# A change to a kernel

A Trainium2 kernel in raw Bass. Each change is traced through the code before it is run; then its result is given, and at the end why.

## The inputs

From the reference program:

~~~python
D_MODEL = 1024
BATCH = 1
SEQ = 256
DEPTH = 2
D_CONV_A = 512
CONV_A_WIDTH = 3
D_CONV_B = 512
CONV_B_WIDTH = 31
N_HEADS = 16
HEAD_DIM = 64
D_ATTN = N_HEADS * HEAD_DIM
BLOCK_Q = 128
N_GROUPS = 4
EXPERTS_PER_GROUP = 8
N_EXPERTS = N_GROUPS * EXPERTS_PER_GROUP
TOP_K = 2
D_EXPERT = 512
ROW_CHUNK = 256
LN_EPS = 1e-5
DEEPNORM_ALPHA = (2 * DEPTH) ** 0.25
DEEPNORM_BETA = (8 * DEPTH) ** -0.25
N_EVEN = (DEPTH + 1) // 2
N_ODD = DEPTH // 2
D_IN_EVEN = 3 * D_CONV_A + 2 * D_CONV_B
D_MIX_EVEN = D_CONV_A + D_CONV_B
RMS_EPS = 1e-6
ROPE_THETA = 500000.0
SSD_HEAD_DIM = 64
SSD_D_INNER = D_MODEL
SSD_HEADS = SSD_D_INNER // SSD_HEAD_DIM
SSD_GROUPS = 4
SSD_D_STATE = 128
SSD_CONV = 4
SSD_CHUNK = 256
SSD_CONV_DIM = SSD_D_INNER + 2 * SSD_GROUPS * SSD_D_STATE
DIL_PAIRS = ((128, 1), (512, 4), (2048, 16))
DIL_HEAD_DIM = 64
DIL_HEADS_PER_GROUP = 8
DIL_HEADS = DIL_HEADS_PER_GROUP * len(DIL_PAIRS)
DIL_QKV = DIL_HEADS * DIL_HEAD_DIM
MOBA_HEAD_DIM = 64
def setup_inputs(seed=0):
    out = dict(first_inputs(seed))
    for name, value in second_inputs(seed + 1).items():
        if name != "x":
            out[name + "_2"] = value
    return out
def setup_inputs(seed=0):
    import zlib
    import numpy as np
    out = dict(_drawn_inputs(seed))
    spreads = {}
    factors = {'even_conv_b_bias': 3.97,
     'even_norm_b_b': 7.411,
     'router_group_b': 8.0,
     'router_expert_b': 6.291,
     'even_conv_b_2': 6.188,
     'even_q_norm_2': 8.0,
     'even_k_norm_2': 8.0,
     'odd_norm_w_2': 5.751,
     'odd_q_norm_2': 8.0,
     'odd_k_norm_2': 8.0}
    for name, (base, spread) in spreads.items():
        noise = np.random.default_rng([zlib.crc32(name.encode()), seed]).standard_normal(out[name].shape)
        drawn = base * np.exp(spread * noise) if base else spread * noise
        out[name] = jnp.asarray(drawn.astype(out[name].dtype))
    for name, factor in factors.items():
        out[name] = (out[name] * factor).astype(out[name].dtype)
    return out
~~~

## The kernel

This version passes the check below. Parts that the changes do not touch are left out, as marked.

~~~python
from contextlib import ExitStack
import numpy as np
import concourse.bass as bass
from concourse import mybir
F32 = mybir.dt.float32
I32 = mybir.dt.int32
ALU = mybir.AluOpType
ACT = mybir.ActivationFunctionType
AX = mybir.AxisListType.X
P = 128
TOK = 256
D = 1024
KT = D // P
ALPHA = 4 ** 0.25
LN_EPS, RMS_EPS = 1e-5, 1e-6
NEG = -1e30
EXPERTS, GROUPS, PER_GROUP = 32, 4, 8
QUAD = 4
# ... lines 19 to 24 stand in the diff
SB_PAIRS = SB_HEADS // 2
SSD_HEADS = 16
CONV_A, CONV_B = 3, 31
DIAG_TAPS = 7
VECTOR_TAPS = CONV_B - DIAG_TAPS
# ... lines 30 to 36 left out
STAGE_CHUNKS = [7, QUAD_CHUNKS * QUADS, 8, QUAD_CHUNKS * QUADS, 19, 10]
BASE = [sum(STAGE_CHUNKS[:n]) for n in range(len(STAGE_CHUNKS))]
CONV, MOE0, STICK, MOE1, SSD, MOBA = range(6)
TURNS = ["x0", "x1", "x2", "x3", "h4", "qk0", "y4", "qk1", "qk2", "h5", "qk3", "qk4"]
TURN = {name: n for n, name in enumerate(TURNS)}
def layout(items):
    at, out = 0, {}
# ... lines 44 to 57 left out
def constants():
# ... lines 59 to 61 left out
    def put(name, value, at=0):
        a, b = CONST[name]
        value = np.asarray(value, np.float32)
        c[:, a + at:a + at + value.shape[-1]] = value
    put("ident", row == col)
    put("alpha", (row == col) * np.float32(ALPHA))
    put("upto", row <= col)
    put("ones", np.ones((P, P)))
# ... lines 70 to 76 stand in the diff
        out = []
        for t, s in ((0, 0), (1, 0), (1, 1)):
# ... lines 79 to 96 left out
def build(nc, a, out, first=0, last=5):
# ... lines 98 to 100 left out
    turn = {n: k for k, n in enumerate(turns)}
    base, at = {}, 0
    for n in on:
        base[n] = at
# ... lines 105 to 109 left out
    with ctx:
# ... lines 111 to 113 left out
        def sem(name):
            if name not in sems:
                sems[name] = ctx.enter_context(nc.semaphore(name))
            return sems[name]
# ... lines 118 to 125 left out
        ps = ctx.enter_context(nc.psum_tensor("ps", [P, 8, 512], F32))
        def bank(b):
            return ps[:, b, :]
        def C(name):
            return con[:, CONST[name][0]:CONST[name][1]]
# ... lines 131 to 140 left out
        ident, ones = C("ident"), C("ones")
        x = x_w[:, :].rearrange("p (t c) -> p t c", t=2)
        xT = xT_w.rearrange("p (k t) -> p k t", k=KT)
        lnr = ln_w.rearrange("p (r c) -> p r c", r=2)
# ... lines 145 to 151 left out
        mv = sm(4, "p (t s) -> p t s", t=2)
        rstd = sm(2, "p (t s) -> p t s", t=2)
        lg = sm(72, "p (t n) -> p t n", t=2)
        gm = sm(2, "p (t n) -> p t n", t=2)
        ge = sm(8, "p (t n) -> p t n", t=2)
        gate = sm(2, "p (t n) -> p t n", t=2)
        g1h = sm(8, "p (t n) -> p t n", t=2)
        tie4 = sm(8, "p (t n) -> p t n", t=2)
        picked = sm(64, "p (t g j) -> p t g j", t=2, g=4)
        el = sm(16, "p (t n) -> p t n", t=2)
        tie8 = sm(16, "p (t n) -> p t n", t=2)
        top = sm(4, "p (n t o) -> p n t o", n=2, t=2)
# ... lines 164 to 168 left out
        s32 = sm(64, "p (t n) -> p t n", t=2)
        wt32 = sm(64, "p (t n) -> p t n", t=2)
        rankm = sm(72, "p (t n) -> p t n", t=2)
        cnt_f = sm(1)
        ge_m = sm(8, "p (t n) -> p t n", t=2)
        gap, gidx = sm(2), sm(2)
        cnt_i = sb("cnt_i", 1, I32)
        root_w = sb("root_w", 3 * TOK)
        x_in = sem("x_in")
        const_in = sem("const_in")
        ln_in = sem("ln_in")
        w_in = [sem(f"w_in{s}") for s in range(RING)]
        chunk_done = sem("chunk_done")
        transposed = sem("transposed")
        moved_T = sem("moved_T")
        x_ready = [sem(f"x_ready{t}") for t in range(2)]
        tile_out = sem("tile_out")
# ... lines 186 to 189 left out
        def wait_x(eng, stage, tiles=(0, 1)):
            for t in tiles:
                if stage == first:
                    eng.wait_ge(x_in, 32)
                else:
                    eng.wait_ge(x_ready[t], stage - first)
        def out_no(stage):
            return sum(n not in (MOE0, MOE1) for n in on if n <= stage)
# ... lines 198 to 200 left out
            def add(self, ins):
                ins.then_inc(self.sem, 1)
                self.n += 1
# ... lines 204 to 208 left out
            def run(self, ins):
                self.add(ins)
                self.settle()
# ... lines 212 to 222 left out
        r = Region()
        pick = r(2 * P, "p (t e s) -> p t e s", t=2, e=QUAD)
# ... lines 225 to 230 stand in the diff
        extra = [w.rearrange("p (k n) -> p k n", k=4) for w in extra_words]
        pick_w = root_w[:, 0:2 * P].rearrange("p (t e s) -> p t e s", t=2, e=QUAD)
        back = root_w[:, 2 * P:2 * P + TOK]
# ... lines 234 to 254 left out
        def sq_words(n):
            at = 0 if n == 0 and SSD in on else 4096
            return arena[:, at:at + D]
        def rope_words(n):
            at = D + (0 if n == 0 and SSD in on else 4096)
# ... lines 260 to 271 left out
        at_h = at_qk
# ... lines 273 to 281 left out
        def layer_no(stage):
            return sum(s in on for s in (MOE0, MOE1) if s <= stage)
# ... lines 284 to 295 left out
        def _(sp):
            sp.dma_start(con[:, 0:P], a["constants"][:, 0:P]).then_inc(x_in, 16)
            sp.dma_start(x, a["x"][0].rearrange("(t p) c -> p t c", p=P)).then_inc(x_in, 16)
            def load(g, src):
                if seq[g] >= RING:
                    sp.wait_ge(chunk_done, in_ring[seq[g] - RING] + 1)
                sp.dma_start(slots[slot(g)], src).then_inc(w_in[slot(g)], 16)
# ... lines 303 to 306 left out
            def experts(stage, layer):
                b0 = base[stage]
                for j in range(QUAD_CHUNKS):
                    if j not in EXTRA:
# ... lines 311 to 318 stand in the diff
                        .then_inc(sem("m_spare_in" if j == SPARE else "m_extra_in"), 16)
                for j in range(QUAD_CHUNKS):
                    load(b0 + QUAD_CHUNKS + j, expert_chunk(layer, 1, j))
                with sp.Fori(2, QUADS) as i:
                    for j in range(QUAD_CHUNKS):
                        b = slot(b0 + QUAD_CHUNKS + j)
                        sp.wait_ge(chunk_done, i * QUAD_CHUNKS + (b0 + j - RING + 1))
                        sp.dma_start(slots[b], expert_chunk(layer, i, j))\
                            .then_inc(w_in[b], 16)
                sp.wait_ge(sem("m_counted"), layer + 1)
                n = sp.value_load(cnt_i[0:1, :], min_val=0, max_val=TOK)
                more_chunk = sem(f"m{layer}_more_chunk")
                with sp.If(n > SLOTS):
                    sp.wait_ge(chunk_done, b0 + QUAD_CHUNKS * QUADS)
                    with sp.Fori(0, ROUNDS - 1) as rnd:
                        with sp.If(n - rnd * SLOTS > SLOTS):
                            with sp.Fori(0, QUADS) as i:
                                for j in range(QUAD_CHUNKS):
                                    if j % RING == 0:
                                        sp.wait_ge(more_chunk, rnd * (QUAD_CHUNKS * QUADS)
# ... lines 339 to 360 left out
        def _(pool):
            step = Steps(pool, "pool_step")
            def rotate(grp, gains):
                mul = ALU.mult
                for w in range(2):
# ... lines 366 to 384 left out
                    x1, x2 = qk[:, :, :, 0:8], qk[:, :, :, 8:16]
                    cos, sin = (C(n).rearrange("p (t j) -> p t j", t=2).unsqueeze(2)
                                .broadcast_to([P, 2, 8, 8]) for n in ("cos", "sin"))
                    part = rope_words(grp)
# ... lines 389 to 396 left out
            for n, stage in enumerate(on):
                if stage <= MOE1:
                    kind = "ffn" if stage % 2 else "mix"
                    if n:
                        for t in range(2):
                            pool.wait_ge(x_ready[t], n)
                    if kind == "ffn":
                        pool.wait_ge(chunk_done, base[stage] + SPARE + 1)
                    for k, v in enumerate((a[f"ln_{kind}_g"], a[f"ln_{kind}_b"])):
                        pool.dma_start(lnr[:, k, :], v[stage // 2:stage // 2 + 1, :]
                                       .broadcast_to([P, D])).then_inc(ln_in, 16)
                if stage == STICK:
                    for pr in range(SB_PAIRS):
                        sp = sk_sp[:, pr % 2]
                        pool.wait_ge(sem("sk_sp"), pr + 1)
# ... lines 412 to 423 stand in the diff
                    pool.wait_ge(sem("ss_y_taken"), 1)
                    for t in range(2):
                        pool.tensor_tensor(ss_y[:, t], ss_y[:, t], ss_z[:, t], ALU.mult)\
# ... lines 427 to 429 left out
                    pool.tensor_tensor(y4, y4, ss_ss.unsqueeze(2).broadcast_to([P, 8, 256]),
                                       ALU.mult).then_inc(sem("ss_y"), 1)
                    rotate(1, gains)
                    rotate(2, gains)
                if stage == MOBA:
                    rotate(g_no(3), gains)
# ... lines 436 to 453 stand in the diff
                for m in range(4):
                    o = ps[:, b0 + m // 2, (m % 2) * TOK:(m % 2 + 1) * TOK]
                    for k in range(KT):
                        ins = pe.matmul(o, w[:, k, m * P:(m + 1) * P], xT[:, k, :],
                                        start=(k == 0), stop=(k == KT - 1))
                ins.then_inc(chunk_done, 1)
            def tokens(g, b0):
# ... lines 461 to 466 left out
                ins.then_inc(chunk_done, 1)
# ... lines 468 to 472 left out
            def output_tile(g0, n_chunks, mixT, scale, c, t, seeded=False):
# ... lines 474 to 485 left out
                if t == 1:
                    ins.then_inc(chunk_done, 1)
                elif c == n_chunks - 1:
                    ins.then_inc(tile_out, 1)
            def output(g0, n_chunks, mixT, scale, first_chunk=0, before=lambda c, t: None):
                for c in range(first_chunk, n_chunks):
                    for t in range(2):
                        before(c, t)
# ... lines 494 to 500 stand in the diff
                pe.wait_ge(const_in, 32)
# ... lines 502 to 509 left out
                for m in range(4):
                    o = ps[:, 6 + m // 2, (m % 2) * TOK:(m % 2 + 1) * TOK]
                    for k in range(DIAG_TAPS):
                        at = VECTOR_TAPS + k
# ... lines 514 to 532 left out
            def moe_round(tag, rnd, chunk, arrived, peeled, place):
                def s(name):
                    return sem(f"{tag}_{name}")
                def gather(half):
                    for k in range(4):
                        for t in range(2):
                            kk = 4 * half + k
                            ins = pe.matmul(ps[:, 6 + half, k * P:(k + 1) * P],
                                            x[:, t, kk * P:(kk + 1) * P],
                                            pick[:, t].rearrange("p e s -> p (e s)"),
                                            start=(t == 0), stop=(t == 1))
# ... lines 544 to 557 stand in the diff
                                for q in range(QUAD):
                                    ins = pe.matmul(
                                        ps[q * SLOTS:(q + 1) * SLOTS, 4 + e % 2, 0:TOK]
# ... lines 561 to 566 left out
                            ins.then_inc(chunk, 1)
                    def turn_hidden(e):
# ... lines 569 to 575 stand in the diff
                            turn_hidden(e - 1)
                    pe.wait_ge(s("weighted"), i + (n2 + 1))
                    pe.wait_ge(s("hidden_turned"), i * QUAD + (n2 * QUAD + QUAD - 1))
                    for t in range(2):
                        ins = pe.transpose(ps[:, 4, t * P:(t + 1) * P],
# ... lines 581 to 590 stand in the diff
                        w = chunk_at(2 * QUAD + k)
                        for n in range(2):
                            for e in range(QUAD):
# ... lines 594 to 598 left out
                        ins.then_inc(chunk, 1)
                    pe.wait_ge(s("yg_moved"), i * 2 + (n2 * 2 + 2))
                    pe.wait_ge(s("back_moved"), i + (n2 + 1))
                    for t in range(2):
                        for n in range(2):
# ... lines 604 to 631 stand in the diff
                        g = b0 + QUAD_CHUNKS + j
                        eng.wait_ge(w_in[slot(g)], i * (16 * QUAD_CHUNKS // RING)
                                    + 16 * (seq[g] // RING + 1 - QUAD_CHUNKS // RING))
                    elif j in EXTRA:
                        if j == EXTRA[0]:
                            eng.wait_ge(sem("m_extra_in"), 16 * (len(EXTRA) - 1) * (layer + 1))
                        elif j == SPARE:
                            eng.wait_ge(sem("m_spare_in"), 16 * (layer + 1))
                    else:
                        arrive(eng, b0 + j)
# ... lines 642 to 644 left out
                pe.wait_ge(sem("m_counted"), layer + 1)
                n = pe.value_load(cnt_i[0:1, :], min_val=0, max_val=TOK)
                with pe.If(n > SLOTS):
                    pe.sem_inc(sem(f"m{layer}_more_chunk"), 1)
                    with pe.Fori(0, ROUNDS - 1) as rnd:
                        with pe.If(n - rnd * SLOTS > SLOTS):
                            def more(eng, i, j):
                                if j % RING == 0:
                                    eng.wait_ge(sem(f"m{layer}_more_in"),
                                                rnd * (16 * QUAD_CHUNKS * QUADS)
                                                + i * (16 * QUAD_CHUNKS) + 16 * (j + RING))
                            moe_round(f"m{layer}_more", rnd, sem(f"m{layer}_more_chunk"), more,
                                      None, lambda j: slot4[j % RING])
# ... lines 658 to 664 stand in the diff
                pe.wait_ge(sem("sk_taken"), 1)
                tokens(g + 2, 4)
                units = [(c, part) for c in (3, 4, 5) for part in range(2)]
                def fill():
                    c, part = units.pop(0)
# ... lines 670 to 779 left out
            def attention(grp, ahead, extra=None):
# ... lines 781 to 838 left out
                mix(3)
# ... lines 840 to 846 stand in the diff
                    for k in range(KT):
                        ins = pe.matmul(ps[:, 0, t * 16:(t + 1) * 16], xT[:, k, t * P:(t + 1) * P],
                                        dw[:, k, :], start=(k == 0), stop=(k == KT - 1))
# ... lines 850 to 918 left out
                def before(c, t):
# ... lines 920 to 928 left out
                    elif (c, t) == (2, 0):
                        pe.wait_ge(sem("at_mixT"), 1)
                output(g + 16, 3, mixT12, None, before=before)
# ... lines 932 to 938 stand in the diff
                        half(kind, g + n, part, 4 + 2 * (n % 2))
                no = 1 if SSD in on else 0
                attention(g_no(3), [(kind, g + 4 + n) for n, kind in enumerate("qkv")])
                def first_weights():
                    pe.wait_ge(sem("at_weighed"), no + 1)
# ... lines 944 to 946 left out
                pe.wait_ge(sem("at_weighed"), no + 2)
                pe.wait_ge(sem("at_pT_moved"), 8 * (g_no(4) + 1))
                weights_T(1, 4)
                pe.wait_ge(sem("at_mixT"), no + 1)
                def before(c, t):
                    if (c, t) == (1, 0):
                        pe.wait_ge(sem("at_mixT"), no + 2)
# ... lines 954 to 961 left out
        def _(act):
            step = Steps(act, "act_step")
            roots = [0]
            def roots_table():
# ... lines 966 to 973 stand in the diff
                                   bank(b).rearrange("p (k c) -> p k c", k=4), ACT.Copy,
# ... lines 975 to 985 stand in the diff
            def conv_mixers():
                g = base[CONV]
                move_T("x0", xT)
                act.wait_ge(const_in, 32)
                taps = Q("conv_b")
                for m in range(4):
                    for k in range(DIAG_TAPS):
                        at = m * CONV_B + VECTOR_TAPS + k
                        act.activation(cv_diag[:, m, k, :], ident, ACT.Copy,
                                       scale=taps[:, at:at + 1]).then_inc(sem("cv_diag"), 1)
# ... lines 996 to 999 left out
                act.activation(cv_a.rearrange("p (b m) t -> p b (m t)", b=2), two_banks(4),
                               ACT.Copy).then_inc(sem("cv_a_out"), 1)
# ... lines 1002 to 1005 left out
                for m in range(4):
                    act.activation(cv_mixT[:, 4 + m, :], cv_g[:, m, :], ACT.Silu,
# ... lines 1008 to 1015 stand in the diff
                n1, n2 = rnd * (QUADS + 1), rnd * QUADS
# ... lines 1017 to 1024 stand in the diff
                        act.activation(hidT[:, e, :], ps[:, 4 + e % 2, 0:P],
                                       ACT.Copy).then_inc(s("hidden_turned"), 1)
                    for e in range(QUAD):
                        act.wait_ge(chunk, i * QUAD_CHUNKS + (first_chunk + 2 * e + 2))
                        act.activation(sg[:, e % 2, :], ps[:, 4 + e % 2, 0:P],
                                       ACT.Silu).then_inc(s("silu"), 1)
                        if e:
# ... lines 1032 to 1043 stand in the diff
                act.activation(dexp[:, :, 0], gap, ACT.Exp).then_inc(sem("exp_out"), 1)
                silu_table()
                moe_round("m", layer, chunk_done, base[stage])
                act.wait_ge(sem("m_counted"), layer + 1)
                n = act.value_load(cnt_i[0:1, :], min_val=0, max_val=TOK)
                with act.If(n > SLOTS):
                    with act.Fori(0, ROUNDS - 1) as rnd:
                        with act.If(n - rnd * SLOTS > SLOTS):
# ... lines 1052 to 1058 stand in the diff
                def take(c):
                    done(g + c)
                    kind, half = c % 3, c // 3
# ... lines 1062 to 1081 left out
                for n in range(SB_PAIRS + 2):
                    if n < SB_PAIRS:
                        act.wait_ge(sem("sk_az"), n + 1)
                        step.run(act.activation(sk_l[:, n % 2], sk_l[:, n % 2], ACT.Exp,
                                                scale=-1.0))
# ... lines 1087 to 1096 left out
                        take(3 + n // 2)
                    if n >= 2:
# ... lines 1099 to 1106 stand in the diff
                    if grp or kind == "k":
                        act.wait_ge(sem("head_v"), 2 * grp + (kind == "k"))
                    act.activation(sq_words(grp).rearrange("p (t c) -> p t c", t=2), two_banks(b),
# ... lines 1110 to 1254 left out
        def _(dve):
            step = Steps(dve, "dve_step")
            mul, add, sub, eq = ALU.mult, ALU.add, ALU.subtract, ALU.is_equal
            roots = [0]
            def two_banks(b):
                return ps[:, b:b + 2, :]
            def move_T(name, dst, banks=None, column=None):
                if banks is None:
                    banks = (1, 3) if name[0] == "q" else (2, 3)
                for b in banks:
                    kk = b % 2
                    dve.wait_ge(transposed, 4 * turn[name] + b + 1)
                    o = dst[:, 4 * kk:4 * kk + 4, (b // 2) * P:(b // 2 + 1) * P]
                    i = bank(b).rearrange("p (k c) -> p k c", k=4)
                    if column is None:
                        ins = dve.tensor_copy(o, i)
                    else:
# ... lines 1272 to 1323 stand in the diff
                        if k:
                            step.settle_but(3)
# ... lines 1326 to 1377 left out
            def first_max(values, n, rev, vmax, one):
                tie = (tie4 if n == 4 else tie8)
                rv = rev.unsqueeze(1).broadcast_to([P, 2, n])
                step.run(dve.tensor_reduce(vmax, values, AX, ALU.max))
                step.run(dve.tensor_tensor(tie, values, vmax.unsqueeze(2).broadcast_to([P, 2, n]),
                                           eq))
# ... lines 1384 to 1404 stand in the diff
                    dve.tensor_tensor(pick_w, pick, wt, mul).then_inc(s("weighted"), 1)
                    dve.wait_ge(s("weighted"), i + (n2 + 1))
                    choose(bass.ds(i * QUAD + QUAD, QUAD))
                    for e in range(QUAD):
                        dve.wait_ge(s("silu"), i * QUAD + (n2 * QUAD + e + 1))
                        if e >= 2:
                            dve.wait_ge(s("turning"), i * QUAD + (n2 * QUAD + e - 1))
# ... lines 1412 to 1431 stand in the diff
                step.run(dve.tensor_reduce(el, picked.rearrange("p t g j -> p t j g"), AX, add))
# ... lines 1433 to 1440 stand in the diff
                    return dve.tensor_tensor(o.rearrange("p t (g j) -> p t g j", g=4),
# ... lines 1442 to 1450 stand in the diff
                step.run(dve.reciprocal(w12[:, 0, :, 0], w12[:, 1, :, 0]))
                step.run(dve.tensor_tensor(w12[:, 1, :, 0], w12[:, 0, :, 0], dexp[:, :, 0], mul))
                step.run(dve.tensor_tensor(w8, one_hot[:, 0], w12[:, 0].broadcast_to([P, 2, 8]),
                                           mul))
                step.run(dve.tensor_tensor(tie8, one_hot[:, 1], w12[:, 1].broadcast_to([P, 2, 8]),
# ... lines 1456 to 1474 stand in the diff
                        with dve.If(n - rnd * SLOTS > SLOTS):
# ... lines 1476 to 1485 stand in the diff
                move_T("x2", xT)
# ... lines 1487 to 1765 left out
    def put(name, value):
        p[:, PARAM[name][0]:PARAM[name][1]] = value.reshape(P, -1)
# ... lines 1768 to 1807 left out
~~~

## The check

Each version is built for the chip and then run in the instruction-level simulator with its race detector on. The run must end, and the outputs must be finite and agree with the reference within bounds. A version can fail by a data race, a semaphore race, a deadlock, NaN or inf, wrong values, a read of memory that it has not written, or a refusal by the build. The simulator fills memory that was never written with NaN and refuses most reads of bytes that still belong to an earlier tile.

## Change 1, to the kernel above

~~~diff
--- before.py
+++ after.py
@@ -19,6 +19,7 @@
 QUADS = EXPERTS // QUAD
 SLOTS = P // QUAD
 ROUNDS = TOK // SLOTS
+SEAT = 16384.0
 FFN = 512
 QUAD_CHUNKS = 3 * QUAD
 SB_HEADS = 16
@@ -70,7 +71,7 @@
     put("before", row < col)
     put("from_on", row >= col)
     put("mean", np.full((P, P), 1.0 / 512))
-    put("iota", np.broadcast_to(np.arange(SLOTS), (P, SLOTS)))
+    put("iota", np.broadcast_to(SEAT + np.arange(SLOTS), (P, SLOTS)))
     put("rev8", np.broadcast_to(8 - np.arange(8), (P, 8)))
     put("rev4", np.broadcast_to(4 - np.arange(4), (P, 4)))
     def blocks(valid, keys_first):
@@ -225,6 +226,7 @@
         xg = r(KT * P, "p (k s) -> p k s", k=KT)
         sg = r(2 * P, "p (b c) -> p b c", b=2)
         hid = r(2 * P, "p (b c) -> p b c", b=2)
+        lgT = hid.rearrange("p b c -> p (b c)")
         hidT = r(QUAD * P, "p (e c) -> p e c", e=QUAD)
         yg = r(D)
         extra_words = [r(SLOT_WORDS) if j != SPARE else spare_w[:, :] for j in EXTRA]
@@ -311,8 +313,7 @@
                         load(b0 + j, expert_chunk(layer, 0, j))
                         continue
                     if j == EXTRA[0] and stage != first:
-                        for t in range(2):
-                            sp.wait_ge(x_ready[t], stage - first)
+                        sp.wait_ge(chunk_done, b0)
                     if j == SPARE:
                         sp.wait_ge(sem("logits"), layer_no(stage))
                     sp.dma_start(extra_words[j - EXTRA[0]], expert_chunk(layer, 0, j))\
@@ -412,12 +413,6 @@
                         pool.tensor_tensor(sp, sp, C("stick_mul").unsqueeze(1)
                                            .broadcast_to([P, 2, HEAD_COLS]), ALU.mult)\
                             .then_inc(sem("sk_spm"), 1)
-                if stage in (MOE0, MOE1):
-                    pool.wait_ge(ln_in, 32 * (n + 1))
-                    pool.wait_ge(sem("normed"), layer_no(stage))
-                    step.run(pool.tensor_tensor(x[:, 0], x[:, 0], lnr[:, 0, :], ALU.mult))
-                    pool.tensor_tensor(x[:, 0], x[:, 0], lnr[:, 1, :], ALU.add)\
-                        .then_inc(x_ready[0], 1)
                 gains = Q("qk4") if stage == SSD else Q("qk5")
                 if stage == SSD:
                     rotate(0, gains)
@@ -436,18 +431,24 @@
                     rotate(g_no(4), gains)
         @block.tensor
         def _(pe):
-            def transposes(name, src, ready=lambda t: None):
-                for b in range(4):
+            def transposes(name, src, ready=lambda t, kk: None, tiles=(0, 1)):
+                for b in range(2 * tiles[0], 2 * tiles[-1] + 2):
                     t, kk = b // 2, b % 2
-                    if kk == 0:
-                        ready(t)
+                    ready(t, kk)
                     for j in range(4):
                         k = 4 * kk + j
                         ins = pe.transpose(bank(b)[:, j * P:(j + 1) * P],
                                            src[:, t, k * P:(k + 1) * P], ident)
                     ins.then_inc(transposed, 1)
-            def wait_T(name):
-                pe.wait_ge(moved_T, 4 * (turn[name] + 1))
+            def wait_T(name, n=4):
+                pe.wait_ge(moved_T, 4 * turn[name] + n)
+            def normed(stage):
+                def ready(t, kk):
+                    if kk == 0 and stage != first:
+                        pe.wait_ge(sem("x_half"), 2 * (stage - first - 1) + t + 1)
+                    elif stage != first or kk == 0:
+                        wait_x(pe, stage, (t,))
+                return ready
             def channels(g, b0):
                 arrive(pe, g)
                 w = slot8[slot(g)]
@@ -494,7 +495,7 @@
                         output_tile(g0, n_chunks, mixT, scale, c, t)
             def conv_mixers():
                 g = base[CONV]
-                transposes("x0", x, lambda t: wait_x(pe, CONV, (t,)))
+                transposes("x0", x, lambda t, kk: wait_x(pe, CONV, (t,)))
                 wait_T("x0")
                 channels(g, 4)
                 channels(g + 1, 6)
@@ -544,14 +545,16 @@
                     ins.then_inc(s("gathered"), 1)
                 n1, n2 = rnd * (QUADS + 1), rnd * QUADS
                 pe.wait_ge(s("picked"), n1 + 1)
+                gather(0)
                 gather(1)
-                gather(0)
                 def quad(i, chunk_at):
                     def up(e):
                         if e >= 2:
                             pe.wait_ge(s("hidden_turned"), i * QUAD + (n2 * QUAD + e - 1))
                         for half in range(2):
                             j = 2 * e + half
+                            if e == 0:
+                                pe.wait_ge(s("xg_high" if half else "xg_low"), i + (n1 + 1))
                             arrived(pe, i, j)
                             w = chunk_at(j)
                             for k in range(4):
@@ -569,7 +572,6 @@
                         pe.wait_ge(s("hidden"), i * QUAD + (n2 * QUAD + e + 1))
                         pe.transpose(ps[:, 4 + e % 2, 0:P], hid[:, e % 2, :],
                                      ident).then_inc(s("turning"), 1)
-                    pe.wait_ge(s("xg_moved"), i * 2 + (n1 * 2 + 2))
                     for e in range(QUAD):
                         up(e)
                         if e:
@@ -581,10 +583,11 @@
                                            pick_w[:, t].rearrange("p e s -> p (e s)"), ident)
                     ins.then_inc(s("turned"), 1)
                     pe.wait_ge(s("picked"), i + (n1 + 2))
+                    gather(0)
                     gather(1)
-                    gather(0)
                     turn_hidden(QUAD - 1)
-                    pe.wait_ge(s("xg_moved"), i * 2 + (n1 * 2 + 4))
+                    pe.wait_ge(s("xg_low"), i + (n1 + 2))
+                    pe.wait_ge(s("xg_high"), i + (n1 + 2))
                     pe.wait_ge(s("hidden_turned"), i * QUAD + (n2 * QUAD + QUAD))
                     for k in range(4):
                         arrived(pe, i, 2 * QUAD + k)
@@ -604,28 +607,41 @@
                             ins = pe.matmul(bank(2 * t + n), back[:, t * P:(t + 1) * P],
                                             yg[:, n * 512:(n + 1) * 512], start=False,
                                             stop=False, skip_group_check=True)
-                    ins.then_inc(s("scattered"), 1)
+                        ins.then_inc(s("scattered"), 1)
                 if peeled:
                     quad(0, peeled)
                 with pe.Fori(1 if peeled else 0, QUADS) as i:
                     quad(i, place)
             def experts(stage, layer):
-                transposes(f"x{stage}", x, lambda t: wait_x(pe, stage, (t,)))
-                wait_T(f"x{stage}")
+                no, name = layer_no(stage), f"x{stage}"
                 rw = Q("router_w").rearrange("p (l k n) -> p l k n", l=2, k=KT)
-                for t in range(2):
+                def router(t):
                     for k in range(KT):
-                        ins = pe.matmul(ps[:, 4, t * 36:(t + 1) * 36], xT[:, k, t * P:(t + 1) * P],
-                                        rw[:, layer, k, :], start=(k == 0), stop=(k == KT - 1))
-                ins.then_inc(sem("logits"), 1)
+                        ins = pe.matmul(ps[0:36, 6, t * P:(t + 1) * P], rw[:, layer, k, :],
+                                        xT[:, k, t * P:(t + 1) * P],
+                                        start=(k == 0), stop=(k == KT - 1))
+                    ins.then_inc(sem("routed"), 1)
+                def logits(t):
+                    pe.wait_ge(sem("lgT_moved"), 2 * (no - 1) + t + 1)
+                    return pe.transpose(ps[:, 4, t * 36:(t + 1) * 36],
+                                        lgT[0:36, t * P:(t + 1) * P], ident[0:36, 0:36])
+                transposes(name, x, normed(stage), (0,))
+                wait_T(name, 2)
+                router(0)
+                transposes(name, x, normed(stage), (1,))
+                logits(0)
+                wait_T(name)
+                router(1)
+                logits(1).then_inc(sem("logits"), 1)
                 residual(C("alpha"))
-                pe.wait_ge(sem("chosen"), layer_no(stage))
+                pe.wait_ge(sem("chosen"), no)
                 pe.matmul(ps[:, 5, 0:32], C("before"), s32[:, 0, :], start=True, stop=True)
                 pe.matmul(ps[:, 5, 32:64], ones, s32[:, 0, :], start=True, stop=False)
-                pe.matmul(ps[:, 5, 32:64], C("before"), s32[:, 1, :], start=False, stop=True)
-                pe.matmul(ps[:, 5, 64:96], ones, s32[:, 0, :], start=True, stop=False)
-                pe.matmul(ps[:, 5, 64:96], ones, s32[:, 1, :], start=False, stop=True)\
+                pe.matmul(ps[:, 5, 32:64], C("before"), s32[:, 1, :], start=False, stop=True)\
                     .then_inc(sem("ranked"), 1)
+                pe.matmul(ps[:, 4, TOK:TOK + 32], ones, s32[:, 0, :], start=True, stop=False)
+                pe.matmul(ps[:, 4, TOK:TOK + 32], ones, s32[:, 1, :], start=False, stop=True)\
+                    .then_inc(sem("totalled"), 1)
                 b0 = base[stage]
                 def arrived(eng, i, j):
                     if not isinstance(i, int):
@@ -658,7 +674,7 @@
                     pe.sem_inc(sem(f"m{layer}_more_over"), 1)
             def stick_breaking():
                 g = base[STICK]
-                transposes("x2", x, lambda t: wait_x(pe, STICK, (t,)))
+                transposes("x2", x, normed(STICK))
                 wait_T("x2")
                 channels(g, 4)
                 channels(g + 1, 6)
@@ -840,7 +856,7 @@
                 fill()
             def ssd_dilated():
                 g = base[SSD]
-                transposes("h4", at_h, lambda t: pe.wait_ge(sem(f"h_ready{t}"), 1))
+                transposes("h4", at_h, lambda t, kk: pe.wait_ge(sem(f"h_ready{t}"), 1))
                 wait_T("h4")
                 dw = Q("dt_w").rearrange("p (k n) -> p k n", k=KT)
                 for t in range(2):
@@ -932,7 +948,8 @@
             def block_attention():
                 g = base[MOBA]
                 transposes("h5", at_h,
-                           lambda t: pe.wait_ge(sem(f"h_ready{t}"), 2 if first <= SSD else 1))
+                           lambda t, kk: pe.wait_ge(sem(f"h_ready{t}"),
+                                                    2 if first <= SSD else 1))
                 wait_T("h5")
                 for n, kind in enumerate(("q", "k", "v", "gate")):
                     for part in range(2):
@@ -966,8 +983,8 @@
                 act.preload_act_table_set("natural_log_exp_and_others")
             def silu_table():
                 act.preload_act_table_set("silu_and_others")
-            def move_T(name, dst, scale=1.0):
-                for b in (0, 2) if name[0] == "q" else (0, 1):
+            def move_T(name, dst, scale=1.0, banks=None):
+                for b in banks or ((0, 2) if name[0] == "q" else (0, 1)):
                     act.wait_ge(transposed, 4 * turn[name] + b + 1)
                     kk = b % 2
                     act.activation(dst[:, 4 * kk:4 * kk + 4, (b // 2) * P:(b // 2 + 1) * P],
@@ -975,11 +992,11 @@
                                    scale=scale).then_inc(moved_T, 1)
             def done(g):
                 act.wait_ge(chunk_done, g + 1)
-            def root(n):
+            def root(n, at=0):
                 roots[0] += 1
                 act.wait_ge(sem("squares"), roots[0])
-                y = root_w[:, TOK:TOK + n]
-                step.run(act.activation(y, root_w[:, 0:n], ACT.Ln))
+                y = root_w[:, TOK + at:TOK + at + n]
+                step.run(act.activation(y, root_w[:, at:at + n], ACT.Ln))
                 act.activation(y, y, ACT.Exp, scale=-0.5).then_inc(sem("roots"), 1)
             def two_banks(b):
                 return ps[:, b:b + 2, :]
@@ -1008,8 +1025,8 @@
                                    bias=Q("norm_b")[:, m:m + 1], scale=Q("norm_g")[:, m:m + 1])\
                         .then_inc(sem("cv_mixed"), 1)
                 roots_table()
-                root(1)
-                root(1)
+                root(1, 0)
+                root(1, 1)
             def moe_round(tag, rnd, chunk, first_chunk):
                 def s(name):
                     return sem(f"{tag}_{name}")
@@ -1017,8 +1034,8 @@
                 def move_xg(count):
                     act.wait_ge(s("gathered"), count)
                     act.activation(xg[:, 4:8, :], ps[:, 7, :].rearrange("p (k s) -> p k s", k=4),
-                                   ACT.Copy).then_inc(s("xg_moved"), 1)
-                move_xg(n1 * 2 + 1)
+                                   ACT.Copy).then_inc(s("xg_high"), 1)
+                move_xg(n1 * 2 + 2)
                 with act.Fori(0, QUADS) as i:
                     def move_hidden(e):
                         act.wait_ge(s("turning"), i * QUAD + (n2 * QUAD + e + 1))
@@ -1032,12 +1049,19 @@
                             move_hidden(e - 1)
                     act.wait_ge(s("turned"), i + (n2 + 1))
                     act.activation(back, ps[:, 4, 0:TOK], ACT.Copy).then_inc(s("back_moved"), 1)
-                    move_xg(i * 2 + (n1 * 2 + 3))
+                    move_xg(i * 2 + (n1 * 2 + 4))
                     move_hidden(QUAD - 1)
                     act.wait_ge(chunk, i * QUAD_CHUNKS + (first_chunk + QUAD_CHUNKS))
                     act.activation(yg[:, 0:512], bank(6), ACT.Copy).then_inc(s("yg_moved"), 1)
             def experts(stage, layer):
-                move_T(f"x{stage}", xT)
+                def move_lgT(t):
+                    act.wait_ge(sem("routed"), 2 * (layer_no(stage) - 1) + t + 1)
+                    act.activation(lgT[0:36, t * P:(t + 1) * P], ps[0:36, 6, t * P:(t + 1) * P],
+                                   ACT.Copy).then_inc(sem("lgT_moved"), 1)
+                move_T(f"x{stage}", xT, banks=(0, 1))
+                move_lgT(0)
+                move_T(f"x{stage}", xT, banks=(2,))
+                move_lgT(1)
                 act.wait_ge(sem("exp_arg"), 2 * layer_no(stage) - 1)
                 act.activation(ge, ge_m, ACT.Exp).then_inc(sem("exp_out"), 1)
                 act.wait_ge(sem("exp_arg"), 2 * layer_no(stage))
@@ -1052,7 +1076,8 @@
                             moe_round(f"m{layer}_more", rnd, sem(f"m{layer}_more_chunk"),
                                       rnd * (QUAD_CHUNKS * QUADS) + 1)
                 roots_table()
-                root(2)
+                root(1, 0)
+                root(1, 1)
             def stick_breaking():
                 g = base[STICK]
                 move_T("x2", xT)
@@ -1099,8 +1124,8 @@
                         act.wait_ge(sem("sk_o"), n - 1)
                         act.activation(sk_mixT[:, n - 2, :], ps[:, 4 + n % 2, 0:TOK], ACT.Copy)\
                             .then_inc(sem("sk_oT"), 1)
-                root(1)
-                root(1)
+                root(1, 0)
+                root(1, 1)
             def take(grp, kind, g, b=0):
                 act.wait_ge(chunk_done, g + 1)
                 if kind in "qk":
@@ -1272,52 +1297,68 @@
                         f = column[:, 4 * kk:4 * kk + 4].unsqueeze(2).broadcast_to([P, 4, P])
                         ins = dve.tensor_tensor(o, i, f, mul)
                     ins.then_inc(moved_T, 1)
-            def inv_root(o, i, scale, eps):
+            def root_parts(o, at=0):
                 n = int(np.prod(o.shape[1:]))
                 dims = {2: "p (a) -> p a", 3: "p (a b) -> p a b"}[len(o.shape)]
                 size = {} if len(o.shape) == 2 else {"b": o.shape[2]}
-                v, y, w = (root_w[:, TOK * q:TOK * q + n].rearrange(dims, **size)
-                           for q in range(3))
+                return (root_w[:, TOK * q + at:TOK * q + at + n].rearrange(dims, **size)
+                        for q in range(3))
+            def root_begin(o, i, scale, eps, at=0):
+                v, y, w = root_parts(o, at)
                 dve.tensor_scalar(v, i, scale, eps, mul, add).then_inc(sem("squares"), 1)
                 roots[0] += 1
-                dve.wait_ge(sem("roots"), roots[0])
+                return roots[0]
+            def root_end(o, n, at=0):
+                v, y, w = root_parts(o, at)
+                dve.wait_ge(sem("roots"), n)
                 step.run(dve.tensor_tensor(w, v, y, mul))
                 step.run(dve.tensor_tensor(w, w, y, mul))
                 step.run(dve.tensor_scalar(w, w, -0.5, 1.5, mul, add))
                 step.run(dve.tensor_tensor(o, y, w, mul))
+            def inv_root(o, i, scale, eps):
+                root_end(o, root_begin(o, i, scale, eps))
             def layer_norm(stage):
-                split = stage in (CONV, STICK)
+                rows = 32 * (stage - first + 1)
+                begun = {}
+                def arrived(t):
+                    if stage in (MOE0, MOE1):
+                        dve.wait_ge(sem("m_scattered"), 2 * QUADS * layer_no(stage) - 1 + t)
+                    elif t == 0:
+                        dve.wait_ge(tile_out, out_no(stage))
+                    else:
+                        dve.wait_ge(chunk_done, base[stage] + STAGE_CHUNKS[stage])
                 def statistics(t):
                     for n in range(2):
                         step.add(dve.bn_stats(stats[:, t, n, :], bank(2 * t + n)))
                     step.settle()
                     step.run(dve.bn_aggr(mv[:, t, :], stats[:, t].rearrange("p n s -> p (n s)")))
+                    begun[t] = root_begin(rstd[:, t], mv[:, t, 1:2], 1.0, LN_EPS, t)
+                def centred(t):
+                    dve.wait_ge(ln_in, rows)
+                    step.add(dve.scalar_tensor_tensor(
+                        x[:, t].rearrange("p (n c) -> p n c", n=2), two_banks(2 * t),
+                        mv[:, t, 0:1], lnr[:, 0, :].rearrange("p (n c) -> p n c", n=2),
+                        sub, mul))
                 def scaled(t):
-                    return dve.tensor_scalar(x[:, t].rearrange("p (n c) -> p n c", n=2),
-                                             two_banks(2 * t), mv[:, t, 0:1], rstd[:, t, 0:1],
-                                             sub, mul)
-                def gained(t):
-                    dve.wait_ge(ln_in, 32 * (stage - first + 1))
-                    step.run(dve.tensor_tensor(x[:, t], x[:, t], lnr[:, 0, :], mul))
-                    dve.tensor_tensor(x[:, t], x[:, t], lnr[:, 1, :], add)\
-                        .then_inc(x_ready[t], 1)
-                if split:
-                    for t in range(2):
-                        if t == 0:
-                            dve.wait_ge(tile_out, out_no(stage))
-                        else:
-                            dve.wait_ge(chunk_done, base[stage] + STAGE_CHUNKS[stage])
-                        statistics(t)
-                        inv_root(rstd[:, t], mv[:, t, 1:2], 1.0, LN_EPS)
-                        step.run(scaled(t))
-                        gained(t)
+                    root_end(rstd[:, t], begun[t], t)
+                    for n in range(2):
+                        part = x[:, t, n * 512:(n + 1) * 512]
+                        ins = dve.scalar_tensor_tensor(part, part, rstd[:, t, 0:1],
+                                                       lnr[:, 1, n * 512:(n + 1) * 512], mul, add)
+                        ins.then_inc(x_ready[t] if n else sem("x_half"), 1)
+                arrived(0)
+                statistics(0)
+                centred(0)
+                if stage in (MOE0, MOE1):
+                    arrived(1)
+                    statistics(1)
+                    scaled(0)
                 else:
-                    statistics(0)
+                    scaled(0)
+                    arrived(1)
                     statistics(1)
-                    inv_root(rstd[:, :, 0], mv[:, :, 1], 1.0, LN_EPS)
-                    scaled(0).then_inc(sem("normed"), 1)
-                    step.run(scaled(1))
-                    gained(1)
+                centred(1)
+                scaled(1)
             def taps(src, dst, w, n, which, bias=None):
                 for k in which:
                     for m in range(4):
@@ -1384,21 +1425,24 @@
                 step.run(dve.tensor_tensor(tie, tie, rv, mul))
                 step.run(dve.tensor_reduce(gidx, tie, AX, ALU.max))
                 step.run(dve.tensor_tensor(one, rv, gidx.unsqueeze(2).broadcast_to([P, 2, n]), eq))
-            def moe_round(tag, rnd, chunk, first_chunk):
+            dims = [P, 2, QUAD, SLOTS]
+            places = C("iota").unsqueeze(1).unsqueeze(1).broadcast_to(dims)
+            def pick_four(four):
+                rk = rankm[:, :, four].unsqueeze(3).broadcast_to(dims)
+                return dve.tensor_tensor(pick, places, rk, eq)
+            def moe_round(tag, rnd, chunk, first_chunk, choose_first=True):
                 def s(name):
                     return sem(f"{tag}_{name}")
                 n1, n2 = rnd * (QUADS + 1), rnd * QUADS
-                dims = [P, 2, QUAD, SLOTS]
-                places = C("iota").unsqueeze(1).unsqueeze(1).broadcast_to(dims)
                 def choose(four):
-                    rk = rankm[:, :, four].unsqueeze(3).broadcast_to(dims)
-                    dve.tensor_tensor(pick, places, rk, eq).then_inc(s("picked"), 1)
+                    pick_four(four).then_inc(s("picked"), 1)
                 def move_xg(count):
                     dve.wait_ge(s("gathered"), count)
                     dve.tensor_copy(xg[:, 0:4, :], ps[:, 6, :].rearrange("p (k s) -> p k s", k=4))\
-                        .then_inc(s("xg_moved"), 1)
-                choose(slice(0, QUAD))
-                move_xg(n1 * 2 + 2)
+                        .then_inc(s("xg_low"), 1)
+                if choose_first:
+                    choose(slice(0, QUAD))
+                move_xg(n1 * 2 + 1)
                 with dve.Fori(0, QUADS) as i:
                     dve.wait_ge(s("gathered"), i * 2 + (n1 * 2 + 2))
                     wt = wt32[:, :, bass.ds(i * QUAD, QUAD)].unsqueeze(3).broadcast_to(dims)
@@ -1412,20 +1456,27 @@
                         dve.tensor_tensor(hid[:, e % 2, :], sg[:, e % 2, :],
                                           ps[:, 4 + e % 2, P:TOK], mul)\
                             .then_inc(s("hidden"), 1)
-                    move_xg(i * 2 + (n1 * 2 + 4))
+                    move_xg(i * 2 + (n1 * 2 + 3))
                     dve.wait_ge(chunk, i * QUAD_CHUNKS + (first_chunk + QUAD_CHUNKS))
                     dve.tensor_copy(yg[:, 512:], bank(7)).then_inc(s("yg_moved"), 1)
             def experts(stage, layer):
                 no = layer_no(stage)
-                move_T(f"x{stage}", xT)
+                dve.memset(rankm[:, :, 32:], 0.0).then_inc(sem("padded"), 1)
+                move_T(f"x{stage}", xT, banks=(3,))
+                dve.wait_ge(sem("padded"), no)
                 dve.wait_ge(sem("logits"), no)
                 rb = Q("router_b")[:, 36 * layer:36 * layer + 36]
                 step.run(dve.tensor_tensor(lg, ps[:, 4, 0:72].rearrange("p (t n) -> p t n", t=2),
                                            rb.unsqueeze(1).broadcast_to([P, 2, 36]), add))
-                gmax = gm[:, :, 0]
-                first_max(lg[:, :, 0:4], 4, C("rev4"), gmax, g1h)
+                gmax, rv4 = gm[:, :, 0], C("rev4").unsqueeze(1).broadcast_to([P, 2, 4])
+                step.run(dve.tensor_reduce(gmax, lg[:, :, 0:4], AX, ALU.max))
                 dve.tensor_tensor(ge_m, lg[:, :, 0:4], gm.broadcast_to([P, 2, 4]), sub)\
                     .then_inc(sem("exp_arg"), 1)
+                dve.wait_ge(sem("exp_arg"), 2 * no - 1)
+                step.run(dve.scalar_tensor_tensor(tie4, ge_m, 0.0, rv4, eq, mul))
+                step.run(dve.tensor_reduce(gidx, tie4, AX, ALU.max))
+                step.run(dve.tensor_tensor(g1h, rv4, gidx.unsqueeze(2).broadcast_to([P, 2, 4]),
+                                           eq))
                 step.run(dve.tensor_tensor(
                     picked, lg[:, :, 4:36].rearrange("p t (g j) -> p t g j", g=4),
                     g1h.unsqueeze(3).broadcast_to([P, 2, 4, 8]), mul))
@@ -1433,8 +1484,6 @@
                 first_max(el, 8, C("rev8"), top[:, 0, :, 0], one_hot[:, 0])
                 step.run(dve.scalar_tensor_tensor(el, one_hot[:, 0], -3e38, el, mul, add))
                 first_max(el, 8, C("rev8"), top[:, 1, :, 0], one_hot[:, 1])
-                dve.tensor_tensor(gap, top[:, 1, :, 0], top[:, 0, :, 0], sub)\
-                    .then_inc(sem("exp_arg"), 1)
                 step.run(dve.tensor_tensor(s8, one_hot[:, 0], one_hot[:, 1], add))
                 four = [P, 2, 4, 8]
                 def spread(o, i):
@@ -1442,9 +1491,17 @@
                                              g1h.unsqueeze(3).broadcast_to(four),
                                              i.unsqueeze(2).broadcast_to(four), mul)
                 spread(s32, s8).then_inc(sem("chosen"), 1)
+                dve.tensor_tensor(gap, top[:, 1, :, 0], top[:, 0, :, 0], sub)\
+                    .then_inc(sem("exp_arg"), 1)
                 dve.wait_ge(sem("exp_out"), 2 * no - 1)
                 gt = gate[:, :, 0]
                 step.run(dve.tensor_reduce(gt, ge, AX, add))
+                dve.wait_ge(sem("chosen"), no)
+                dve.wait_ge(sem("ranked"), no)
+                step.run(dve.scalar_tensor_tensor(
+                    rankm[:, :, 0:32], s32, SEAT,
+                    ps[:, 5, 0:64].rearrange("p (t n) -> p t n", t=2), mul, add))
+                pick_four(slice(0, QUAD)).then_inc(sem("m_picked"), 1)
                 dve.wait_ge(sem("exp_out"), 2 * no)
                 step.run(dve.tensor_scalar(w12[:, 1, :, 0], dexp[:, :, 0], 1.0, None, add))
                 step.run(dve.tensor_tensor(w12[:, 1, :, 0], w12[:, 1, :, 0], gt, mul))
@@ -1456,19 +1513,14 @@
                                            mul))
                 step.run(dve.tensor_tensor(w8, w8, tie8, add))
                 step.run(spread(wt32, w8))
-                step.run(dve.memset(rankm, -1.0))
-                dve.wait_ge(sem("ranked"), no)
-                step.run(dve.scalar_tensor_tensor(
-                    rankm[:, :, 0:32], ps[:, 5, 0:64].rearrange("p (t n) -> p t n", t=2), 1.0,
-                    s32, add, mul))
-                step.run(dve.tensor_scalar(rankm[:, :, 0:32], rankm[:, :, 0:32], -1.0, None, add))
-                step.run(dve.tensor_reduce(cnt_f, ps[:, 5, 64:96], AX, ALU.max))
+                dve.wait_ge(sem("totalled"), no)
+                step.run(dve.tensor_reduce(cnt_f, ps[:, 4, TOK:TOK + 32], AX, ALU.max))
                 dve.tensor_copy(cnt_i[:, :], cnt_f).then_inc(sem("m_counted"), 1)
-                moe_round("m", layer, chunk_done, base[stage])
+                moe_round("m", layer, chunk_done, base[stage], False)
                 dve.wait_ge(sem("m_counted"), layer + 1)
                 n = dve.value_load(cnt_i[0:1, :], min_val=0, max_val=TOK)
                 with dve.If(n > SLOTS):
-                    dve.wait_ge(sem("m_scattered"), QUADS * (layer + 1))
+                    dve.wait_ge(sem("m_scattered"), 2 * QUADS * (layer + 1))
                     dve.tensor_scalar(rankm, rankm, -float(SLOTS), None, add)\
                         .then_inc(sem(f"m{layer}_more_lowered"), 1)
                     with dve.Fori(0, ROUNDS - 1) as rnd:
@@ -1476,10 +1528,10 @@
                             dve.wait_ge(sem(f"m{layer}_more_lowered"), rnd + 1)
                             moe_round(f"m{layer}_more", rnd, sem(f"m{layer}_more_chunk"),
                                       rnd * (QUAD_CHUNKS * QUADS) + 1)
-                            dve.wait_ge(sem(f"m{layer}_more_scattered"), rnd * QUADS + QUADS)
+                            dve.wait_ge(sem(f"m{layer}_more_scattered"),
+                                        rnd * (2 * QUADS) + 2 * QUADS)
                             dve.tensor_scalar(rankm, rankm, -float(SLOTS), None, add)\
                                 .then_inc(sem(f"m{layer}_more_lowered"), 1)
-                dve.wait_ge(sem("m_scattered"), QUADS * (layer + 1))
                 layer_norm(stage)
             def stick_breaking():
                 g = base[STICK]
~~~

### Trace

1. Hunks in order.
- `SEAT = 16384.0`; `iota` becomes SEAT + 0..31.
- `lgT` is a flat view of `hid`, [128, 256].
- SP: the loads into `extra_words` wait on `chunk_done >= b0` instead of `x_ready`.
- Pool: the MoE gain and bias block goes, with its waits on `ln_in` and `normed` and its `x_ready[0]` increment.
- PE: `transposes` gains `tiles` and `ready(t, kk)`; `wait_T` gains `n`; `normed` waits on the new `x_half`.
- PE `moe_round`: gather order swapped; `xg_moved` split into `xg_low` and `xg_high`; `scattered` now counts once per `t`.
- PE `experts`: router into `ps[0:36, 6]`, transpose into bank 4, new `routed`, `lgT_moved`, `totalled`; totals go to `ps[:, 4, 256:288]`.
- ACT: `move_T` banks, `root(n, at)`, `move_lgT`.
- DVE: `root_begin`/`root_end`, new `layer_norm`, `pick_four`, `padded`, rank encoding with SEAT, doubled `m_scattered` targets.

2. Transposes of `x1` and `x3`. PE writes banks 0, 1 (tile 0), then 2, 3, one `transposed` increment each, so `b + 1` still names bank b. ACT now moves banks 0, 1, 2 and DVE bank 3. `wait_T(name, 2)` precedes the transposes of tile 1, so only ACT's moves of banks 0 and 1 can bring `moved_T` to 4·turn + 2. `wait_T(name)` needs all four. The wait is unambiguous.

3. `x_half` and `x_ready`. Each `scaled(t)` adds 1 to `x_half` (columns 0:512) and 1 to `x_ready[t]`. With first = 0: MOE0 waits 1, 2; STICK 3, 4; MOE1 5, 6. Stages 0 to 2 supply 2 each, all from DVE. `kk == 0` reads k = 0..3, columns 0:512; `kk == 1` goes through `wait_x`. `x_ready[0]` still gets one increment per stage, now from DVE in place of Pool.

4. Does the transpose into banks 0, 1 overrun the norm's read of them? `centred(0)` reads `two_banks(0)` with `step.add`; `root_end` runs `step.run`, whose `settle` comes before the `x_half` instruction. The body of `settle` is left out. The same settle covers `centred(t)` writing `x` before `scaled(t)` reads it. Arithmetic: (v − mean)·g·rstd + b equals the former form.

5. Router, bank 6. `router(0)` writes `ps[0:36, 6, 0:128]`; ACT reads it after `routed`. Can `router(1)` hit bank 6 during that read? `logits(0)` waits `lgT_moved >= 2(no−1)+1` earlier on PE, so no. `gather(0)` follows `logits(1)`, which waits on the second move. Shapes: lhsT [128, 36], rhs [128, 128]; the transpose takes [36, 128] with `ident[0:36, 0:36]` to [128, 36]; all fp32, all starting at partition 0. ACT writes `lgT[0:36]` before each read. DVE writes `hid` only after `silu`, which follows those transposes on PE.

6. Bank 4. DVE reads `ps[:, 4, 0:72]` after `logits`, in a `step.run` ahead of `chosen`; the totals matmuls follow `pe.wait_ge(sem("chosen"), no)`. DVE reads `ps[:, 4, 256:288]` after `totalled`. The next PE write to bank 4 is `up(0)`, which waits `xg_low >= i + n1 + 1`; DVE issues that copy after the `step.run` reduce into `cnt_f`, so the read has ended. Bank 5 is read in a `step.run` before `m_picked`, and `up(1)` comes after `picked`.

7. Gather counts, n1 = 0. Prologue: `gather(0)` gives 1, `gather(1)` gives 2; DVE waits 1 for bank 6, ACT waits 2 for bank 7. Trip 0: 3 and 4 against `i*2+3`, `i*2+4`. Trip 7: 17 and 18 = 2·9, the base for n1 = 9. `xg_low` and `xg_high` get 9 per round; waits run 1, 2 on trip 0 and 8, 9 on trip 7. Do the new gathers overwrite `yg` copies out of banks 6, 7? The scatter of the previous trip waits `yg_moved`. `m_picked`: 1 from `pick_four` plus 8, still 9 per layer.

8. `scattered`: 2 per quad, 16 per layer. `arrived(0)` waits 15 (layer 0) or 31, which is t = 0 of the last quad, banks 0, 1; `arrived(1)` waits 16 or 32. DVE reads banks 0, 1 while PE writes 2, 3: different banks. In the extra rounds DVE waits `rnd*16 + 16` before leaving, which covers both tiles.

9. Ranks. Chosen: 16384 + rank, exact in fp32; unchosen: rank in 0..255, never equal to `iota`, and lowering by 32 moves it further away. Padding columns hold 0. The memset of `rankm[:, :, 32:]` is ordered before `choose` by `padded`. The earlier layer's writes to `rankm` precede many settled steps. `tie4 = (ge_m == 0)·rv4` matches the former tie test; its read of `ge_m` is covered by `exp_arg >= 2no−1`.

10. `dve.wait_ge(sem("exp_arg"), 2*no−1)` and the ACT waits: both increments come from DVE in the former order (`ge_m`, then `gap`). `gap` reads `top`, written under `step.run`. `pick_four` writes `pick`, and the next write of `pick` follows `gathered >= n1*2+2`. The product into `pick_w` reads `pick` after the same wait.

11. `root_w` aliases `pick_w` (0:256) and `back` (256:512). In MoE `root_begin` writes column 0 or 1 after `m_scattered >= 15`; `pick_w` was read by the `turned` transposes, earlier on PE, and the Trainium skill (PSUM — Partial Sum Buffer) states that matmuls complete in program order. Safe so far.

12. ACT's half of the root. `root(1, 0)` writes `y = root_w[:, 256:257]`, which is `back[:, 0]`, after `squares`, hence after scatter t = 0 of the last quad. Scatter t = 0 reads `back[:, 0:128]` and is complete; t = 1 reads `back[:, 128:256]`, words 384:512, untouched by columns 256, 257. `w` lies at 512, 513. No overlap remains.

13. Root counts. ACT now runs two roots per MoE stage and DVE begins two; for the layer norm, 2 per stage in stages 0 to 3 on both sides. `root_end(…, begun[0])` waits n while `squares` n+1 may be issued; `roots` comes from ACT alone, in order. Columns at = 0 and 1 are disjoint. `statistics(1)` writes `mv[:, 1]`, and `centred(0)` reads `mv[:, 0]`.

14. SP loads into `extra_words` at `chunk_done >= b0`: PE has ended the last output chunk of the previous stage, which consumed `mixT`. DVE's norm still runs, on PSUM, `x`, `lnr`, `stats`, `root_w`; `extra_words` come from `Region`, except the one for `SPARE`, which is `spare_w`; `lnr` comes from `ln_w`. The previous stage's region layout and the allocation of `spare_w` are left out. The spare load still waits `logits`. Pool reloads `lnr` after both `x_ready[t] >= n`, each raised by the last reader of that tile.

15. `residual(C("alpha"))` writes banks 0 to 3 after `wait_T(name)`, so all four moves have ended. ACT order: move 0, 1, `move_lgT(0)`, move 2; PE issues tile 1's transposes before `logits(0)`, so no cycle forms.

16. No fault follows from the printed lines: counts agree on first and last trips and each bank hand-over has a wait. The riskiest new access is the earlier DMA into `extra_words`, closed by `sp.wait_ge(chunk_done, b0)` as far as printed; next is the totals write to bank 4, closed by `chosen` and `xg_low`. The forecast is a pass, with a data race as the residual risk.

Verdict before the run: it passes the check (chance of passing: 66 in 100).

### Result

The version passed the check. It also gave the right result on a Trainium2 chip.

## Why change 1 passed

A near version failed with a data race:

~~~text
PsumBankConflict: PSUM bank conflict (core 0): DVE READ(ps) and the earlier PE WRITE(ps) both use PSUM bank 5, partitions 0-31, and nothing orders them: the earlier instruction is PE instruction #291 and engine DVE is only synchronized with PE instructions through #289.
Prior Instruction I-1330 :  PE Matmult out=[dt.float32@ps_set+2624:[[4096, 128], [1, 32]]] in=[dt.float32@small_set+332:[[640, 128], [1, 32]], dt.float32@constants_sb_set+384:[[3660, 128], [1, 128]]] start_tensor_calc=False stop_tensor_calc=True tile_size=(128, 128) tile_position=(0, 0)  update:S[totalled]++1
[cut]
~~~

From that version to this one:

~~~diff
--- before.py
+++ after.py
@@ -640,6 +640,6 @@
                 pe.matmul(ps[:, 5, 32:64], C("before"), s32[:, 1, :], start=False, stop=True)\
                     .then_inc(sem("ranked"), 1)
-                pe.matmul(ps[:, 5, 64:96], ones, s32[:, 0, :], start=True, stop=False)
-                pe.matmul(ps[:, 5, 64:96], ones, s32[:, 1, :], start=False, stop=True)\
+                pe.matmul(ps[:, 4, TOK:TOK + 32], ones, s32[:, 0, :], start=True, stop=False)
+                pe.matmul(ps[:, 4, TOK:TOK + 32], ones, s32[:, 1, :], start=False, stop=True)\
                     .then_inc(sem("totalled"), 1)
                 b0 = base[stage]
@@ -1515,5 +1515,5 @@
                 step.run(spread(wt32, w8))
                 dve.wait_ge(sem("totalled"), no)
-                step.run(dve.tensor_reduce(cnt_f, ps[:, 5, 64:96], AX, ALU.max))
+                step.run(dve.tensor_reduce(cnt_f, ps[:, 4, TOK:TOK + 32], AX, ALU.max))
                 dve.tensor_copy(cnt_i[:, :], cnt_f).then_inc(sem("m_counted"), 1)
                 moe_round("m", layer, chunk_done, base[stage], False)
~~~

The change makes `ranked` fire earlier, on the third rank matmul, so the two totals matmuls now run after it. After `dve.wait_ge(sem("ranked"), no)` DVE reads `ps[:, 5, 0:64]` into `rankm`, with no wait on `totalled`. The deciding rule is in the Trainium skill (PSUM — Partial Sum Buffer): two engines in one bank and quadrant at once collide, even on disjoint columns. The message applies the same rule.

In the near version the totals stayed in `ps[:, 5, 64:96]`. I-1330 writes `ps_set+2624`, which is 5·512 + 64, and raises `totalled`. DVE was synchronized through #289, two instructions before #291, which fits the `ranked` matmul. The message is cut before it names the DVE read; of the printed DVE reads of bank 5 in that version, only the `rankm` one is ordered behind `ranked` and not behind `totalled`. In the original kernel `ranked` sat on the last totals matmul, which covered that read.

This version writes `ps[:, 4, TOK:TOK + 32]`, so bank 5 gets no write between `ranked` and that read. Bank 4 is free: DVE's read of `ps[:, 4, 0:72]` settles before `chosen`, and PE waits for `chosen`. The reduce into `cnt_f` waits on `totalled` and settles before the `xg_low` copy that `up(0)` waits for. This version was also right on a chip; no chip run of the near version is shown.

The trace in hindsight. Step 6 decided it: `chosen`, `totalled` and `xg_low` order bank 4, and `m_picked` orders the bank 5 read against `up(1)`. It never asked what the earlier `ranked` leaves uncovered, which is why the totals left bank 5 here, and step 16 ranked that write second, behind the `extra_words` load. The counts in steps 3, 7 and 8 recount correctly. Several steps rested on left-out lines: step 4 (the body of `settle`, on which the `step.run` arguments of steps 6, 9 and 10 also rest), step 14 (the previous stage's region layout and `spare_w`) and step 15 (the banks that `residual` writes). The pass under the race detector settles those doubts for the checked run.

To carry over. When a PE semaphore increment moves to an earlier matmul, list the matmuls now behind it and check that none, with nothing to order it against the read, writes the PSUM bank and quadrant that the waiting engine reads next, whatever the columns. If such a write moves to another bank, check the waits around it there.
